# A change to a kernel

A Trainium2 kernel in Tile. Each change is traced through the code before it is run; then its result is given, and at the end why.

## The inputs

From the reference program:

~~~python
D_MODEL = 1024
BATCH = 1
SEQ = 256
DEPTH = 2
GRID_W = 64
CTX_LEN = 256
N_MIXERS = 2
N_ATT_LAYERS = (DEPTH + 1) // 2
N_MLSTM_LAYERS = DEPTH // 2
ATT_HEADS = 8
ATT_KV_HEADS = 2
ATT_GROUP = ATT_HEADS // ATT_KV_HEADS
ATT_HEAD_DIM = D_MODEL // ATT_HEADS
ROPE_PAIRS_PER_AXIS = ATT_HEAD_DIM // 4
ROPE_THETA = 10000.0
Q_BLOCK = 128
MLSTM_HEADS = 4
MLSTM_V_DIM = D_MODEL // MLSTM_HEADS
MLSTM_QK_DIM = MLSTM_V_DIM // 2
MLSTM_CONV_W = 3
MLSTM_CHUNK = 64
D_FF = 2816
N_MOD = 9
DEEPNORM_ALPHA = (2.0 * DEPTH) ** 0.25
DEEPNORM_BETA = (8.0 * DEPTH) ** -0.25
LN_EPS = 1e-5
RMS_EPS = 1e-6
kernel_name = "hybrid_gqa_mlstm_macaron_dit"
_drawn_inputs = setup_inputs
def setup_inputs(seed: int = 0) -> dict:
    key = jax.random.key(seed)
    ks = jax.random.split(key, 24)
    D = D_MODEL
    HQK = MLSTM_HEADS * MLSTM_QK_DIM
    HV = MLSTM_HEADS * MLSTM_V_DIM
    att_cols = (ATT_HEADS + 2 * ATT_KV_HEADS) * ATT_HEAD_DIM
    ml_cols = 2 * HQK + HV + D + 4 * MLSTM_HEADS
    def nrm(k, shape, scale):
        return jax.random.normal(k, shape, jnp.float32) * scale
    forget_b = jnp.linspace(3.0, 6.0, MLSTM_HEADS, dtype=jnp.float32)
    gnoise = nrm(ks[15], (N_MLSTM_LAYERS, 4, MLSTM_HEADS), 0.1)
    gate_b = gnoise + jnp.stack([jnp.zeros_like(forget_b), forget_b, jnp.zeros_like(forget_b), forget_b], axis=0)[None]
    return {
        "x": nrm(ks[0], (BATCH, SEQ, D), 1.0),
        "c": nrm(ks[1], (BATCH, D), 1.0),
        "ctx": nrm(ks[2], (BATCH, CTX_LEN, D), 1.0),
        "c_ctx": nrm(ks[3], (D,), 1.0),
        "ada_w": nrm(ks[4], (DEPTH, D, N_MOD * D), 0.5 * D ** -0.5),
        "ada_b": nrm(ks[5], (DEPTH, N_MOD * D), 0.02),
        "ln_g": 1.0 + nrm(ks[6], (DEPTH, 3, D), 0.02),
        "ln_b": nrm(ks[7], (DEPTH, 3, D), 0.02),
        "ffn_w_in": nrm(ks[8], (DEPTH, 2, D, 2 * D_FF), D ** -0.5),
        "ffn_w_out": nrm(ks[9], (DEPTH, 2, D_FF, D), DEEPNORM_BETA * D_FF ** -0.5),
        "att_w_in": nrm(ks[10], (N_ATT_LAYERS, D, att_cols), D ** -0.5),
        "att_q_gain": 1.0 + nrm(ks[11], (N_ATT_LAYERS, ATT_HEAD_DIM), 0.02),
        "att_k_gain": 1.0 + nrm(ks[12], (N_ATT_LAYERS, ATT_HEAD_DIM), 0.02),
        "att_w_out": nrm(ks[13], (N_ATT_LAYERS, D, D), DEEPNORM_BETA * D ** -0.5),
        "ml_w_in": nrm(ks[14], (N_MLSTM_LAYERS, D, ml_cols), D ** -0.5),
        "ml_gate_b": gate_b.reshape(N_MLSTM_LAYERS, 4 * MLSTM_HEADS),
        "ml_conv_w": nrm(ks[16], (N_MLSTM_LAYERS, MLSTM_CONV_W, 2 * HQK), MLSTM_CONV_W ** -0.5),
        "ml_conv_b": nrm(ks[17], (N_MLSTM_LAYERS, 2 * HQK), 0.02),
        "ml_norm_g": 1.0 + nrm(ks[18], (N_MLSTM_LAYERS, D), 0.02),
        "ml_w_out": nrm(ks[19], (N_MLSTM_LAYERS, D, D), DEEPNORM_BETA * D ** -0.5),
    }
def setup_inputs(seed=0):
    import zlib
    import numpy as np
    out = dict(_drawn_inputs(seed))
    spreads = {}
    factors = {'ctx': 3.983,
     'ada_b': 6.562,
     'att_q_gain': 23.268,
     'att_k_gain': 28.307,
     'ml_conv_b': 8.0,
     'ml_norm_g': 47.761}
    for name, (base, spread) in spreads.items():
        noise = np.random.default_rng([zlib.crc32(name.encode()), seed]).standard_normal(out[name].shape)
        drawn = base * np.exp(spread * noise) if base else spread * noise
        out[name] = __import__('jax').numpy.asarray(drawn.astype(out[name].dtype))
    for name, factor in factors.items():
        out[name] = (out[name] * factor).astype(out[name].dtype)
    return out
~~~

## The kernel

This version passes the check below. Parts that the changes do not touch are left out, as marked.

~~~python
import math
from contextlib import ExitStack
import numpy as np
import concourse.bass as bass
import concourse.tile as tile
from concourse import mybir
F32 = mybir.dt.float32
F32R = mybir.dt.float32r
BF16 = mybir.dt.bfloat16
I32 = mybir.dt.int32
AF = mybir.ActivationFunctionType
ALU = mybir.AluOpType
AX = mybir.AxisListType
PSUM = bass.MemoryType.PSUM
P = 128
D = 1024
ND = D // P
T = 512
TL = 256
LAT = (0, 256)
CTX = (256, 512)
BOTH = (0, 512)
NF = 22
NFH = 11
ALPHA = (2.0 * 2) ** 0.25
LINE = 16
BLOCK = 64
SH = 16
SHM = 48
LN_EPS = 1e-5
RMS_EPS = 1e-6
HEADS = 8
MH = 4
QK_SCALE = 128.0 ** -0.5
BIG = 1.0e30
RAW = 3
WB = 7
NSTART = 4
PEDOT = {0: (0, 1), 1: (1,), 2: (1,), 4: (1,), 6: (1,)}
WARM = 5
EIGHTH = (2, 4)
FILLED = {6: (0, 1, 2), 7: (3, 4, 5)}
LEAD = 4
TAIL = 4
ATTU = 4
HELD = 2
OUTAT = {18: (0,), 19: (1,), 21: (2,), 23: (3,), 25: (4,), 26: (5,)}
AHEAD = 3
S1B = 5
SQPE = ()
SQA = (7,)
APD = (4, 5, 6, 7)
APA = (0, 1, 2, 3, 4, 5, 6, 7)
QB = 2
SCALE = ('gpsimd', 'vector', 'vector')
FINE = 4
FINE0 = 1
FINEATT = 6
RAWU = 3
MLU = 3
OAT = (2, 3, 4, 5, 6, 7, 7, 8)
RAWSTEP = {(0, 7): 'v', (1, 4): 'r'}
RAWX = 1
FAFTER = 2
LAG = 2
TURNAT = {3: 0, 5: 1, 9: 1, 12: 0}
QAHEAD = 1
SUMSAT = 4
FLIP = 56
BESIDE = {1: (), 2: (2, 3)}
PIECES = 4
DOTS = {
    1: {**{("in", j): 2 for j in range(11)}, **{("out", 0, d): 2 if d < 2 else 1 for d in range(4)}, **{("out", 1, d): 1 for d in range(4)}},
    2: {**{("in", j): 2 for j in range(4)}, **{("in", j): 3 if j < 9 else 2 for j in range(4, 11)}, **{("out", 0, d): 2 if d < 3 else 0 for d in range(4)},
        **{("out", 1, d): 2 if d < 3 else 1 for d in range(4)}},
}
TAILSTEP = {(0, 3, 1): 'bmccccccc', (1, 0, 2): 'c', (1, 0, 6): 'v', (1, 1, 9): 'rxxxxxxxx'}
MTAILSTEP = {(0, 7, 0): 'bmccccccc', (1, 0, 3): 'c', (1, 1, 0): 'v', (1, 6, 0): 'r', (1, 7, 0): 'xxxxxxxx'}
LASTROW = 9
LASTK = 6
MLASTSTEP = {(0, 7, 3): 'bmccccccc'}
LEADSTEP = {
    1: {(0, 0): 'mcccccccc', (2, 1): 'v', (2, 5): 'rxxxxxxxx'},
    2: {(0, 5): 'mcccccccc', (2, 0): 'v', (2, 5): 'rxxxxxxxx'},
}
ATTSTEP = {(1, 1): 'mcccccccc', (3, 6): 'v', (5, 0): 'rxxxxxxxx'}
MLSTEP = {(1, 0): 'mcccccccc', (3, 4): 'v', (3, 7): 'rxxxxxxxx'}
MIXAT = 20
MLLEAD = 7
FILL = (-1, -1, 1, 7)
POOLD = (2, 3, 4, 5)
POOLA = (0, 1, 2, 3, 4, 5, 6)
MAGIC = float(0x5F3759DF - (1 << 22))
V_ADAB = 0
V_LNG = 144
V_LNB = 192
V_CONVW = 240
V_CONVB = 264
V_NORMG = 272
V_GATEB = 280
V_GAIN = 284
V_N = 320
C_ID = 0
C_MASK = 128
C_ROPE = C_MASK + 2 * TL
C_N = C_ROPE + 4 * P
def part_k(part, k):
    return k // 4 * 8 + part * 4 + k % 4
class Stream:
    def __init__(self, b, chunks, sh=0):
        self.b, self.chunks, self.kept = b, chunks, (None, None)
        self.sh = sh if callable(sh) else lambda c: sh
    def __call__(self, i, w=P):
        c, o = divmod(i * P, 1024)
        if self.kept[0] != c:
            self.kept = (c, self.b.chunk(self.chunks[c], self.sh(c)))
        h, l = self.kept[1]
        return h[:, o : o + w], l[:, o : o + w]
class Keep(Stream):
    def __init__(self, b, chunks, sh=0, seen=None):
        super().__init__(b, chunks, sh)
        self.all = dict([seen.kept]) if seen else {}
    def __call__(self, i, w=P):
        c, o = divmod(i * P, 1024)
        if c not in self.all:
            self.all[c] = self.b.chunk(self.chunks[c], self.sh(c))
        h, l = self.all[c]
        return h[:, o : o + w], l[:, o : o + w]
class Body:
    def __init__(self, ctx, tc, a, out):
        self.tc, self.nc, self.a, self.out = tc, tc.nc, a, out
        self.n = 0
        self.sp = ctx.enter_context(tc.tile_pool(name="sp", bufs=1))
        self.pp = ctx.enter_context(tc.tile_pool(name="pp", bufs=1, space=PSUM))
        self.later, self.running = [], []
        self.fence = {}
        self.fine = False
        self.nraw, self.spare = 0, None
    def t(self, shape, dt=F32, tag=None, bufs=None, pool=None):
        self.n += 1
        kw = {"bufs": bufs} if bufs else {}
        return (pool or self.sp).tile(list(shape), dt, name=f"t{self.n}", tag=tag or f"u{self.n}", **kw)
    def tmp(self, w=512):
        return self.t([P, 512], tag="tmp", bufs=6)[:, :w]
    def small(self, w=16):
        return self.t([P, 16], tag="small", bufs=18)[:, :w]
    def mm(self):
        return self.t([P, 512], tag="mm", bufs=6, pool=self.pp)
    def ps(self):
        return self.t([P, 512], tag="ps", bufs=2, pool=self.pp)
    def raw(self, src):
        self.nraw += 1
        if self.spare and self.nraw % (RAW + 1) == 0:
            r = self.t([P, 1024], tag="rawx", bufs=1, pool=self.spare)
        else:
            r = self.t([P, 1024], tag="raw", bufs=RAW)
        self.nc.sync.dma_start(r, src)
        return r
    def pair(self, dt=F32R, sh=0, n=1024):
        w = self.t([P, 2 * 1024 + BLOCK], dt, tag="w", bufs=WB)
        return [w[:, i * 1024 + sh : i * 1024 + sh + n] for i in range(2)]
    def chunk(self, src, sh=0):
        r = self.raw(src)
        h, l = self.pair(sh=sh)
        self.split(r, h, l)
        return h, l
    def split(self, x, h, l):
        self.behind(self.nc.scalar.copy(h, x))
        n = 1 if x.shape[-1] != 1024 else FINE if self.fine else FINE0
        for i in range(n):
            c = slice(i * 1024 // n, (i + 1) * 1024 // n)
            xs, hs, ls = (x, h, l) if n == 1 else (x[:, c], h[:, c], l[:, c])
            self.behind(self.nc.vector.tensor_tensor(out=ls, in0=xs, in1=hs.bitcast(F32), op=ALU.subtract))
    def behind(self, ins):
        last = self.fence.get(ins.ins.engine)
        if last is not None:
            edge = mybir.DependencyInfo(mybir.DependencyClass.NoSync, mybir.DependencyReason.DATA)
            self.tc.add_manual_dep(ins.ins, last.ins.name, edge, reason="behind the start")
    def mm3(self, out, w, x, first, last, pin=False, group=True):
        (wh, wl), (xh, xl) = w, x
        mm = lambda *k, **kw: self.nc.tensor.matmul(*k, skip_group_check=not group, **kw)
        ins = mm(out, wh, xh, start=first, stop=False)
        if pin:
            self.pin(ins)
        mm(out, wh, xl, start=False, stop=False)
        mm(out, wl, xh, start=False, stop=last)
    def x(self, d, g):
        return self.xh[:, d, g[0] : g[1]], self.xl[:, d, g[0] : g[1]]
    def rsqrt(self, v, w, eps, scale=1.0):
        x = self.small(w)
        self.nc.vector.tensor_scalar(x, v, 0.5 * scale, 0.5 * eps, ALU.mult, ALU.add)
        return self.rsqrt_half(x, w)
    def rsqrt_half(self, x, w, pin=lambda ins: ins):
        V = self.nc.vector
        y, z, u = self.small(w), self.small(w), self.small(w)
        pin(V.tensor_scalar(y.bitcast(I32), x.bitcast(I32), -0.5, MAGIC, ALU.mult, ALU.add))
        pin(V.scalar_tensor_tensor(z, y, 2.0, y, ALU.mult, ALU.mult))
        pin(V.tensor_tensor(out=z, in0=z, in1=x, op=ALU.mult))
        pin(V.scalar_tensor_tensor(u, z, 10.0 / 3.0, z, ALU.subtract, ALU.mult))
        pin(V.scalar_tensor_tensor(y, u, 5.0, y, ALU.add, ALU.mult))
        pin(V.tensor_tensor(out=z, in0=y, in1=y, op=ALU.mult))
        pin(V.scalar_tensor_tensor(z, z, 27.0 / 512.0, x, ALU.mult, ALU.mult))
        pin(V.scalar_tensor_tensor(y, z, 0.5625, y, ALU.subtract, ALU.mult, reverse0=True))
        return y
    def setup(self):
# ... lines 206 to 209 left out
        self.mean1, self.half = col[:, 1:2], col[:, 3:4]
        self.ones, self.mean, self.most = (col[:, i : i + 1].broadcast_to([P, P]) for i in range(3))
        self.h = self.t([P, ND, T])
        self.xh = self.t([P, ND, T + BLOCK], F32R)
# ... lines 214 to 219 left out
    def silu_c(self):
        pool = ExitStack()
        self.n += 1
        p = pool.enter_context(self.tc.tile_pool(name=f"cp{self.n}", bufs=1, side="right"))
        self.cp = p
        self.cb = self.t([P, 2, D], pool=p)
        return pool
    def silu_load(self, pin=lambda ins: ins):
        for v in range(2):
            pin(self.nc.sync.dma_start(self.cb[:, v, :], self.a["c2"][v : v + 1, :].broadcast_to([P, D])))
    def silu_all(self):
        pool = self.silu_c()
        self.silu_load()
        self.silu()
        return pool
    def silu(self, pin=lambda ins: ins):
        for v in range(2):
            pin(self.nc.scalar.activation(self.cb[:, v, :], self.cb[:, v, :], AF.Silu))
    def setup_rest(self):
        nc, a = self.nc, self.a
        n = 4 * ND + 2
        first = self.cols[:, LINE : LINE + n]
        self.pin(nc.sync.dma_start(first, a["first"]))
        self.ct = first[:, : 2 * ND].rearrange("p (d v) -> p d v", d=ND)
        self.pin(nc.scalar.activation(first[:, : 2 * ND], first[:, : 2 * ND], AF.Silu))
        self.b01 = first[:, 2 * ND : 4 * ND].rearrange("p (c d) -> p d c", c=2)
        self.two = first[0:2, 4 * ND : n]
        one = first[:, 3 * ND : 4 * ND]
        nc.vector.tensor_scalar(one, one, 1.0, None, ALU.add)
    def setup_last(self):
        self.pin(self.nc.sync.dma_start(self.vec, self.a["vec"]))
        self.pin(self.nc.sync.dma_start(self.ident, self.a["const"][:, C_ID : C_ID + P]))
    def ada_load(self, layer, dt):
        if (layer, dt // ND) not in self.mod:
            self.mod[layer, dt // ND] = self.t([P, 2, ND])
        r = self.t([P, 1024], tag="ada", bufs=PIECES, pool=self.cp)
        self.nc.sync.dma_start(r, self.a["ada_w"][layer, dt])
        return r
    def ada_dot(self, r, layer, dt, v, pin=True):
        nc = self.nc
        to = self.mod[layer, dt // ND][:, v, dt % ND : dt % ND + 1]
        ins = nc.vector.scalar_tensor_tensor(
            self.tmp().bitcast(BF16), r, 1.0, self.cb[:, v, :], ALU.mult, ALU.mult, accum_out=to
        )
        if pin:
            self.pin(ins)
    def ada(self, layer, dt, vecs=(0, 1)):
        r = self.ada_load(layer, dt)
        for v in vecs:
            self.ada_dot(r, layer, dt, v)
    def flush(self):
        while self.waiting:
            r, layer, dt, vecs = self.waiting.pop(0)
            for v in vecs:
                self.ada_dot(r, layer, dt, v)
    def modv(self):
        return self.t([P, 2, ND], tag="modv", bufs=12)
    def mod_part(self, layer, ch, vs, ds):
        c = V_ADAB + layer * 72 + ch * 8
        n = vs.stop - vs.start
        return self.mod[layer, ch][:, vs, ds], self.vec[:, None, c + ds.start : c + ds.stop].broadcast_to([P, n, ds.stop - ds.start])
    def shift_(self, layer, ch, vs=slice(0, 2), ds=slice(0, ND), o=None):
        o = self.modv() if o is None else o
        m, b = self.mod_part(layer, ch, vs, ds)
        self.nc.vector.tensor_tensor(out=o[:, vs, ds], in0=m, in1=b, op=ALU.add)
        return o
    def scale1(self, layer, ch, vs=slice(0, 2), ds=slice(0, ND), o=None):
        o = self.modv() if o is None else o
        m, b = self.mod_part(layer, ch, vs, ds)
        self.nc.vector.scalar_tensor_tensor(o[:, vs, ds], m, 1.0, b, ALU.add, ALU.add)
        return o
    def half_gate(self, layer, ch, n=2):
        o = self.shift_(layer, ch, slice(0, n))
        self.nc.vector.tensor_scalar(o[:, :n], o[:, :n], 0.5, None, ALU.mult)
        return o
    def ln_cols(self, layer, i):
        c = layer * 24 + i * 8
        return self.vec[:, V_LNG + c : V_LNG + c + 8], self.vec[:, V_LNB + c : V_LNB + c + 8]
    def ln_mod(self, layer, i, mod, n=2):
        V = self.nc.vector
# ... lines 300 to 302 left out
        V.tensor_scalar(ab[:, 1], b, ALPHA, None, ALU.mult)
        ml, ch = mod
        s = self.scale1(ml, ch + 1, slice(0, n))
        sh = self.shift_(ml, ch, slice(0, n))
        gb = [x[:, None, :].broadcast_to([P, n, ND]) for x in (g, b)]
        d = self.modv()
        V.tensor_tensor(out=d[:, :n], in0=s[:, :n], in1=gb[1], op=ALU.mult)
        V.tensor_tensor(out=d[:, :n], in0=d[:, :n], in1=sh[:, :n], op=ALU.add)
        V.tensor_tensor(out=s[:, :n], in0=s[:, :n], in1=gb[0], op=ALU.mult)
        return ab, s, d
    def add_sum(self, g, d):
        t0, t1 = g
        if d == ND - 1 and g == LAT:
            return
        if d == 0:
            self.s1[g] = self.t([P, TL], tag="s1", bufs=S1B)
            return
        s = self.s1[g]
        self.nc.vector.tensor_tensor(out=s, in0=self.h[:, 0, t0:t1] if d == 1 else s, in1=self.h[:, d, t0:t1], op=ALU.add)
    def pin(self, ins):
        return self.tc.keep_in_program_order(ins)
    def advance(self, i):
        if next(self.running[i], self) is self:
            self.running.pop(i)
    def steps(self, text):
        for c in text:
            if c in "bB":
                self.running.append(self.begin(LAT if c == "b" else CTX))
            else:
                self.advance(len(self.running) - 1 if c.isupper() else 0)
    def norm(self, g, coef, keep=True, nxt=True, alone=False):
        nc, V, S = self.nc, self.nc.vector, self.nc.scalar
# ... lines 335 to 351 left out
        for d in range(ND):
# ... lines 353 to 355 left out
            if raw:
# ... lines 357 to 359 left out
                V.scalar_tensor_tensor(self.xl[:, d, TL:T], z, c, xh.bitcast(F32), ALU.mult, ALU.subtract)
            q = self.tmp(w)
            S.activation(q, z, AF.Square)
            if d in (SQA if alone else SQPE):
                sums[d] = q, q
                continue
            eng = nc.gpsimd if d in (POOLA if alone else POOLD) else V
            if eng not in sums:
                sums[eng] = q, None
# ... lines 369 to 379 left out
        for i in range(n):
            for k, (s2, _) in enumerate(sums.values()):
                mm(var[:, i : i + 1], cols(s2, i), self.half, start=k == 0, stop=k == len(sums) - 1)
        x = self.small(n)
        pin = self.pin
        if most:
            dl = self.ps()
            mm(dl[:, :w], self.mean, last, start=True, stop=True)
            c2 = self.small(n)
            for i in range(n):
                c = var[:, n + i : n + i + 1]
                V.tensor_scalar(c2[:, i : i + 1], c, c, -0.5, ALU.mult, ALU.mult)
            V.scalar_tensor_tensor(x, var[:, :n], 0.5 * LN_EPS, c2, ALU.add, ALU.add)
        else:
            V.tensor_scalar(x, var[:, :n], 0.5 * LN_EPS, None, ALU.add)
        r = self.rsqrt_half(x, n, pin)
        dg = self.tmp(w)
        pin(V.tensor_tensor(
            out=dg.rearrange("p (n f) -> p n f", n=n), in0=self.ident[:, None, :].broadcast_to([P, n, P]),
            in1=r[:, :, None].broadcast_to([P, n, P]), op=ALU.mult,
        ))
        if most:
            dls = self.t([P, TL], tag="dl", bufs=1)
            pin(V.tensor_copy(dls, dl[:, :w]))
            eng = [nc.gpsimd if d in (APA if alone else APD) else V for d in range(ND)]
            for d in range(ND):
                if eng[d] is not V:
# ... lines 407 to 417 left out
        for d in range(ND):
# ... lines 419 to 422 left out
            ab, c, e = coef()
            x = self.tmp(w)
            xh = self.xh[:, d, t0:t1]
            e = e[:, v, d : d + 1]
# ... lines 427 to 433 left out
    def modulate(self, z, d, g, c, e, eng):
        t0, t1 = g
        x = self.tmp(t1 - t0)
        xh = self.xh[:, d, t0:t1]
        self.nc.scalar.activation(xh, z, AF.Identity, bias=e, scale=c)
        self.nc.scalar.activation(x, z, AF.Identity, bias=e, scale=c)
        eng.tensor_tensor(out=self.xl[:, d, t0:t1], in0=x, in1=xh.bitcast(F32), op=ALU.subtract)
    def residual(self, n, pin=lambda ins: ins):
        for _ in range(min(n, len(self.later))):
            z, a, b, r = self.later.pop(0)
            if b is None:
                self.nc.scalar.activation(z, z, AF.Copy, scale=a)
            else:
                pin(self.nc.vector.scalar_tensor_tensor(z, z, a, r, ALU.mult, ALU.mult))
                self.nc.scalar.activation(z, z, AF.Identity, bias=b)
    def ffn_g(self, j, pa, pu, g, raw=False):
        nc, V = self.nc, self.nc.vector
# ... lines 451 to 454 left out
        gh, gl = self.gt[j]
        sl = self.tmp(n)
        if raw:
            rs, dr = self.raw_norm
            us = []
            for o in (pa, pu):
                c, u = self.small(2), self.tmp(n)
                V.tensor_copy(c, o[:, n : n + 2])
                V.tensor_tensor(out=u, in0=o[:, :n], in1=rs, op=ALU.mult)
# ... lines 464 to 472 left out
    def fast_operands(self, st):
        n = ND // 2 * TL
        x = self.t([P, 6 * n], F32R, pool=st)
        self.t([P, FLIP], pool=st)
        self.made = [[x[:, (2 * i + p) * n : (2 * i + p + 1) * n].rearrange("p (k f) -> p k f", f=TL) for p in range(2)] for i in range(3)]
    def fast_sums(self, i):
        V = self.nc.vector
        lo, up = slice(2 * i, 2 * i + 2), slice(ND // 2 + 2 * i, ND // 2 + 2 * i + 2)
        made = lambda k: [x[:, lo, :] for x in self.made[k]]
        def at(ks, g):
            return self.xh[:, ks, g[0] : g[1]], self.xl[:, ks, g[0] : g[1]]
        def whole(ks, g):
            o = self.tmp().rearrange("p (k f) -> p k f", k=2)
            h, l = at(ks, g)
            V.tensor_tensor(out=o, in0=h.bitcast(F32), in1=l.bitcast(F32), op=ALU.add)
            return o
        a, b = whole(lo, LAT), whole(lo, CTX)
        V.tensor_tensor(out=a, in0=a, in1=b, op=ALU.subtract)
        self.split(a, *at(lo, CTX))
        c = whole(up, CTX)
        V.tensor_tensor(out=b, in0=c, in1=b, op=ALU.subtract)
# ... lines 494 to 500 left out
        nc, V, S = self.nc, self.nc.vector, self.nc.scalar
# ... lines 502 to 528 left out
        def product(o, name, x, first, last):
            for k in range(ND // 2):
                c = slice(k * P, (k + 1) * P)
                self.mm3(o, [y[:, c] for y in w[name]], x(k), first and k == 0, last and k == ND // 2 - 1, group=False)
# ... lines 533 to 545 left out
        V.tensor_tensor(out=a, in0=a, in1=yv, op=ALU.add)
# ... lines 547 to 550 left out
        V.tensor_tensor(out=a, in0=a, in1=u, op=ALU.mult)
        gh, gl = self.gt[j] = tuple(self.t([P, self.gw], F32R, tag=k, bufs=self.gn, pool=self.gp) for k in ("gh", "gl"))
        self.split(a, gh, gl)
    def ffn(self, layer, s, gate, groups, side, start=None, cpool=None):
        nc, V = self.nc, self.nc.vector
# ... lines 556 to 558 left out
        with self.tc.tile_pool(name=f"ffn{li}", bufs=1) as gp:
# ... lines 560 to 564 left out
            def unit_in(j, w, g, steps={}, ks=range(ND), ps=None, xs={}):
                n = g[1] - g[0]
                pa, pu = ps or (self.mm(), self.mm())
                for k in ks:
                    for part, o in ((0, pa), (1, pu)):
                        self.mm3(o[:, :n], w(part_k(part, k)), xs.get(k) or self.x(k, g), k == 0, k == ND - 1)
                    self.steps(steps.get((j, k), ""))
                if ks[-1] < ND - 1:
                    return pa, pu
                self.ffn_g(j, pa, pu, g)
# ... lines 575 to 590 left out
            for hf in range(2):
# ... lines 592 to 634 left out
                for d in range(body):
                    if cpool and not hf and d == SUMSAT:
# ... lines 637 to 640 left out
                        st = more.enter_context(self.tc.tile_pool(name=f"st{self.n}", bufs=1, side="right"))
# ... lines 642 to 654 left out
    def ffn_last(self, layer, gate):
        nc, V, S, a = self.nc, self.nc.vector, self.nc.scalar, self.a
        pin = self.pin
        w_in = a["ffn_in"][layer * 2 + 1]
        with self.tc.tile_pool(name="ffnl", bufs=1) as gp:
# ... lines 660 to 666 left out
            def unit_in(j, g, steps={}):
                n = g[1] - g[0]
                w, pa, pu = stream(j), self.mm(), self.mm()
                for k in range(ND):
                    for part, o in ((0, pa), (1, pu)):
                        self.mm3(o[:, :n], w(part_k(part, k)), self.x(k, g), k == 0, k == ND - 1)
                    self.steps(steps.get((j, k), ""))
                return pa, pu
# ... lines 675 to 710 left out
            def weights(k):
                r, m = self.raw(a["ffn_last"][k]), self.small(1)
                V.scalar_tensor_tensor(r, r, 1.0, row, ALU.mult, ALU.mult, accum_out=m)
                V.tensor_scalar(m, m, -1.0 / D, None, ALU.mult)
                h, l = ws[k] = self.pair()
                S.activation(h, r, AF.Identity, bias=m)
                V.scalar_tensor_tensor(l, r, m, h.bitcast(F32), ALU.add, ALU.subtract)
            def products(k, tt, blocks):
                gs = [x[:, tt * P : (tt + 1) * P] for x in self.gt[k]]
                for g, w in ((0, 0), (0, 1), (1, 0)):
                    for o, i, n, k0, k1 in blocks:
                        pin(nc.tensor.matmul(
                            o, gs[g], ws[k][w][:, i : i + n], start=k == k0 and g == w == 0, stop=k == k1 - 1 and g == 1,
                        ))
# ... lines 725 to 763 left out
    def mix_unit(self, gate, groups, d, w, g, base, ks, total, steps={}):
        t0, t1 = g
        y = self.mm()
        for i, k in enumerate(ks):
            self.mm3(y[:, : t1 - t0], w(base + i), self.x(k, g), i == 0, i == len(ks) - 1)
            self.steps(steps.get((int(g == CTX), d, i), ""))
        self.mix_sum(gate, groups, d, y, g, total)
    def mix_sum(self, gate, groups, d, y, g, total):
        V = self.nc.vector
        t0, t1 = g
        for gg in groups:
            if gg[0] >= t0 and gg[1] <= t1:
                v = 0 if gg[0] == 0 else 1
                z = self.h[:, d, gg[0] : gg[1]]
                V.scalar_tensor_tensor(z, y[:, gg[0] - t0 : gg[1] - t0], gate[:, v, d : d + 1], z, ALU.mult, ALU.add)
                if total:
                    self.add_sum(gg, d)
    def token_product(self, o, ws, w, tt, step=lambda k: None, ks=range(ND)):
        c = slice(tt * P, (tt + 1) * P)
        mm = self.nc.tensor.matmul
        for k in ks:
            wh, wl = ws(k * w // P, w)
            mm(o, self.xh[:, k, c], wh, start=k == 0, stop=False)
            mm(o, self.xh[:, k, c], wl, start=False, stop=False)
            mm(o, self.xl[:, k, c], wh, start=False, stop=k == ND - 1)
            step(k)
    def attention(self, gate, side):
        nc, V, S, a = self.nc, self.nc.vector, self.nc.scalar, self.a
        with self.tc.tile_pool(name="att", bufs=1) as gp:
# ... lines 793 to 802 left out
            def part(blk, tt, step=lambda k: None, ks=range(ND)):
                if blk not in ws:
                    ws[blk] = Keep(self, [a["att_in"][blk, i] for i in range(2)], SHM)
                if blk % 2 == 0 and ks[0] == 0:
                    acc[blk // 2, tt] = self.mm()
                o = acc[blk // 2, tt]
                self.token_product(o[:, blk % 2 * TL : (blk % 2 + 1) * TL], ws[blk], TL, tt, step, ks)
            def evac(blk, tts):
# ... lines 811 to 821 left out
                for i in range(n):
                    for j, (q, o) in enumerate(zip(qs, os)):
                        S.activation(q[:, i, :], o[:, i, :], AF.Copy, scale=r[:, j * n + i : j * n + i + 1])
                m = 4 // len(tts)
                return [lambda i=i: turn(blk, tts, i, min(m, n - i), qs) for i in range(0, n, m)]
            def turn(blk, tts, i, m, qs):
                w, c = len(tts) * P, slice(tts[0] * P, (tts[-1] + 1) * P)
                h0 = (blk - 1) * 4 + i
                tp = self.ps()
# ... lines 831 to 834 left out
                if tts[0] == 0:
                    tab = tabs[0 if blk else 1]
                    u, x = (self.tmp(m * w).rearrange("p (k f) -> p k f", f=w) for _ in range(2))
                    cs = [tab[:, k, None, :].broadcast_to([P, m, w]) for k in range(2)]
                    V.tensor_tensor(out=u, in0=tp, in1=cs[0], op=ALU.mult)
                    for k in range(2):
                        r, q = slice(k * 64, k * 64 + 64), slice(64 - k * 64, P - k * 64)
                        V.tensor_tensor(out=x[r], in0=tp[q], in1=cs[1][q], op=ALU.mult)
                    o = qT[:, h0 : h0 + m, c] if blk else u
# ... lines 844 to 852 left out
            def queries(hd):
                if hd < HEADS:
                    qs[hd] = [t([P, T], F32R, tag=k, bufs=QB) for k in ("qh", "ql")]
                    self.split(qT[:, hd, :], *qs[hd])
            def scores(hd, i):
# ... lines 858 to 867 left out
                V.tensor_reduce(mx, s.rearrange("p (n f) -> p n f", n=n), AX.X, ALU.min)
                e = self.tmp()
                for j in range(n):
                    S.activation(
# ... lines 872 to 913 left out
            def turns(n, most=2):
                for _ in range(most):
                    if wait and wait[0][0] <= n:
                        wait.pop(0)[1]()
            def done(n, blk, tts, lag=LAG):
                wait.extend((n + lag + i, f) for i, f in enumerate(evac(blk, tts)))
            n = 0
            for tiles in ((0, 1), (2, 3)):
                assert len(self.running) == (tiles == (0, 1))
                for blk in range(3):
                    for tt in tiles:
# ... lines 925 to 944 left out
            for tt in range(2):
                for blk in (4, 5):
# ... lines 947 to 949 left out
                    if (blk, tt) == (4, 1):
                        turns(n + LAG, len(wait))
                        queries(0)
                    turns(n)
            done(0, 2, (0, 1))
            def rest(n):
                for tt in (2, 3):
                    if FILL[tt] == n:
                        part(4, tt)
                        part(5, tt)
                        done(0, 2, (tt,))
                if n in TURNAT:
                    wait.pop(TURNAT[n])[1]()
            subs = [(hd, i) for hd in range(HEADS) for i in range(3)]
            es, pt = [], []
            for n in range(max(len(subs) + AHEAD, MIXAT + ND)):
                if n < len(subs):
                    hd, i = subs[n]
                    if i == QAHEAD:
                        queries(hd + 1)
                    es.append(scores(*subs[n]))
                if AHEAD <= n < len(subs) + AHEAD:
                    values(*subs[n - AHEAD], es[n - AHEAD], pt)
                rest(n)
# ... lines 974 to 995 left out
    def mlstm(self, gate, side):
        nc, V, S, a = self.nc, self.nc.vector, self.nc.scalar, self.a
        with self.tc.tile_pool(name="ml", bufs=1) as gp:
            t = lambda shape, dt=F32, **k: self.t(shape, dt, pool=gp, **k)
            raw = self.tmp(4 * P)
            nc.sync.dma_start(raw, a["const"][:, C_MASK : C_MASK + 4 * P])
            mask, unit, two = t([P, 2, P], F32R), t([P, P], F32R), t([P, 64], F32R)
# ... lines 1003 to 1011 left out
            def product(w, i, g, o=None, step=lambda k: None):
                o = self.mm() if o is None else o
                c = slice(0, TL) if g == LAT else slice(*g)
                for k in range(ND):
                    self.mm3(o[:, c], w(i * ND + k), self.x(k, g), k == 0, k == ND - 1)
                    step(k)
                return o
            def conv(o, n, c, out):
                cw = lambda j: self.vec[:, V_CONVW + j * 8 + c : V_CONVW + j * 8 + c + 1]
                y = self.tmp(n * TL)
                S.activation(y, o[:, : n * TL], AF.Identity, bias=self.vec[:, V_CONVB + c : V_CONVB + c + 1], scale=cw(1))
                y3, o3 = (x.rearrange("p (n f) -> p n f", n=n) for x in (y, o[:, : n * TL]))
                V.scalar_tensor_tensor(y3[:, :, 1:TL], o3[:, :, 0 : TL - 1], cw(0), y3[:, :, 1:TL], ALU.mult, ALU.add)
                V.scalar_tensor_tensor(y3[:, :, 0 : TL - 1], o3[:, :, 1:TL], cw(2), y3[:, :, 0 : TL - 1], ALU.mult, ALU.add)
                S.activation(out, y, AF.Silu)
# ... lines 1027 to 1038 left out
            for n, (ws, i, to) in enumerate(jobs):
# ... lines 1040 to 1045 left out
                if n == MH:
                    rows = [t([P, 2, TL], k[1], tag=k[0], bufs=2) for k in (("ewc", F32), ("pch", F32R), ("pcl", F32R)) for _ in range(2)]
                    rows = [(x if x.dtype == F32 else x.bitcast(F32)).rearrange("p n f -> p (n f)") for x in rows]
                    gs = rows.pop(0)
                    S.activation(gs, o, AF.Identity, bias=self.vec[:, V_GATEB : V_GATEB + 1], scale=1.0)
                    columns = self.gate_rows(gs, t, *rows)
                else:
                    conv(o, 2, MH + i, kT[:, i, :])
# ... lines 1054 to 1058 left out
            def values(blk, tt):
                o = self.mm()
                self.token_product(o, w_v[blk], 512, tt)
                h = vh[:, tt, 2 * blk : 2 * blk + 2, 0:TL]
                o2 = o.rearrange("p (n f) -> p n f", n=2)
                S.copy(h, o2)
                wait.append((vl(tt, 2 * blk, 2), o2, h))
                if blk and tt != 2:
                    while wait:
                        l, o2, h = wait.pop(0)
                        V.tensor_tensor(out=l, in0=o2, in1=h.bitcast(F32), op=ALU.subtract)
# ... lines 1070 to 1080 left out
            def inner(hd, dr):
# ... lines 1082 to 1091 left out
                c = self.ps().rearrange("p (n m f) -> p n m f", n=2, m=2)
                cm = self.cm.rearrange("p (n f) -> p n f", n=2)[:, :, None, :].broadcast_to([P, 2, 2, P])
                nc.tensor.matmul(c, two[:, row : row + 1].broadcast_to([P, P]), cm, start=True, stop=False)
                c = c.rearrange("p n m f -> p (n m) f")
                nc.tensor.matmul(c[:, 0::3, :], unit, mask[:, dr : dr + 1, :].broadcast_to([P, 2, P]), start=False, stop=True)
                e = t([P, 2, TL], tag="ewc", bufs=2)
                for i in range(2):
# ... lines 1099 to 1105 left out
                for s in range(2):
                    ks = slice(dr, 4, 2) if s == dr else slice(3 * s, 3 * s + 1)
                    n, f0 = (2, 0) if s == dr else (1, s * P)
                    e = t([P, TL], tag="ew", bufs=2)[:, f0 : f0 + n * P]
# ... lines 1110 to 1115 left out
            def outer(hd, dr, pw, hs):
                row = dr * 32 + hd
                for tt in range(2):
                    o = self.mm()
                    ks = [2, 3] + ([0, 1][: tt + 1] if dr == 0 else [0, 1][tt:])
                    for i, s in enumerate(ks):
# ... lines 1122 to 1124 left out
                        mm(o[:, :TL], h, vl(s, hd)[:, 0, :], start=False, stop=False)
                        mm(v2, l, vh[:, s, hd, : TL + 2], start=False, stop=i == len(ks) - 1)
                    dn, rn = self.small(1), self.small(1)
                    V.scalar_tensor_tensor(dn, o[:, TL : TL + 1], o[:, TL + 1 : TL + 2], self.em[:, tt, row : row + 1], ALU.max, ALU.max)
# ... lines 1129 to 1145 left out
            def gated(hd, hs):
                tp = self.ps()
                for tt in range(2):
                    for vv in range(2):
                        nc.tensor.transpose(tp[:, vv * TL + tt * P : vv * TL + (tt + 1) * P], hs[tt][:, vv * P : (vv + 1) * P], self.ident)
                for vv in range(2):
                    d = 2 * hd + vv
                    V.scalar_tensor_tensor(
                        sg[:, d, :], tp[:, vv * TL : (vv + 1) * TL], self.vec[:, V_NORMG + d : V_NORMG + d + 1], sg[:, d, :], ALU.mult, ALU.mult
                    )
            units = [(hd, dr) for hd in range(MH) for dr in range(2)]
            pws, hss = {}, {hd: [None, None] for hd in range(MH)}
            for n in range(len(units) + 3):
                if 0 < n < ND:
                    w_o(n * ND)
                if n < len(units):
                    pws[n] = inner(*units[n])
                if n < 2:
                    values(1, n)
                if 1 <= n <= len(units):
                    hd, dr = units[n - 1]
                    outer(hd, dr, pws[n - 1], hss[hd])
                for i in [i for i in range(ND) if OAT[i] == n]:
                    o = product(w_o, i, LAT)
                    S.activation(sg[:, i, :], o[:, :TL], AF.Tanh, scale=0.5)
                    nc.gpsimd.tensor_scalar(sg[:, i, :], sg[:, i, :], 0.5, 0.5, ALU.mult, ALU.add)
                if n >= 3 and n % 2:
                    hd = (n - 3) // 2
# ... lines 1174 to 1190 left out
    def gate_rows(self, gs, t, ng, ex, lf, sm, kd):
        nc, V, S = self.nc, self.nc.vector, self.nc.scalar
# ... lines 1193 to 1198 left out
        V.scalar_tensor_tensor(lf, gs[64:P], 0.0, ng[64:P], ALU.min, ALU.subtract)
        nc.gpsimd.memset(sm, 0.0)
        F, B = slice(0, 4), slice(32, 36)
        def scan(out, x, init, op):
            V.tensor_tensor_scan(out, x, x, init, op, ALU.bypass)
# ... lines 1204 to 1207 left out
        V.tensor_tensor(out=kd[:, TL:T], in0=gs[0:64, TL:T], in1=sm[:, TL:T], op=ALU.add)
        V.tensor_tensor(out=kd[:, 0:TL], in0=gs[0:64, 0:TL], in1=sm[:, 0:TL], op=ALU.subtract)
# ... lines 1210 to 1212 left out
        V.tensor_tensor(out=m1[F], in0=sm[F, TL : TL + 1], in1=lf[F, TL : TL + 1], op=ALU.add)
        V.tensor_tensor(out=m1[B], in0=sm[B, T - 1 : T], in1=lf[B, T - 1 : T], op=ALU.add)
        V.tensor_tensor(out=m0, in0=m0, in1=m1, op=ALU.max)
        cm = self.tmp(TL)[0:64]
        nc.gpsimd.memset(cm, 0.0)
        scan(cm[F], kd[F, 0:TL], m0[F], ALU.max)
        scan(cm[B][:, ::-1], kd[B, 0:TL][:, ::-1], m0[B], ALU.max)
        em = t([64, TL])
        V.tensor_tensor(out=em, in0=sm[:, 0:TL], in1=cm, op=ALU.add)
        S.activation(em, em, AF.Exp, scale=-1.0)
        self.cm = t([P, TL], F32R)
        S.copy(self.cm[0:64], cm)
        V.tensor_tensor(out=self.cm[64:P], in0=cm, in1=self.cm[0:64].bitcast(F32), op=ALU.subtract)
        def columns():
            tp = self.ps()
            for i, x in enumerate([kd[:, i * P : (i + 1) * P] for i in range(4)] + [em[:, i * P : (i + 1) * P] for i in range(2)]):
                self.pin(nc.tensor.transpose(tp[:, i * 64 : (i + 1) * 64], x, self.ident[0:64, 0:64]))
            kt = t([P, 6, 64])
            V.tensor_copy(kt, tp[:, : 6 * 64].rearrange("p (n f) -> p n f", f=64))
            self.kd, self.em = kt[:, 0:4], kt[:, 4:6]
        return columns
def start(b):
    nc, pin = b.nc, b.pin
    V, S = nc.vector, nc.scalar
    mm = lambda *k, **kw: pin(nc.tensor.matmul(*k, **kw))
    dma = lambda *k: pin(nc.sync.dma_start(*k))
    acc = [b.mm() for _ in range(6)] + [b.ps()]
    dots = b.ps()
    ec = b.cols[:, BLOCK:].rearrange("p (d c v) -> p d c v", d=ND, c=2)
    raws, blocks, ws, xs = {}, {}, {}, {}
    def load_dots(d):
        if d < ND:
            raws[d] = b.pair(F32)
            chs = PEDOT.get(d, ())
            for ch in range(2):
                if ch not in chs:
                    dma(raws[d][ch], b.a["ada_w"][0, ch * ND + d])
            blocks[d] = []
            for i, ch in enumerate(chs):
                r, n = raws[d][ch], len(chs) * P
                dma(r, b.a["ada_p"][list(PEDOT).index(d), i])
                blocks[d] += [r[:, k * n : (k + 1) * n] for k in range(ND // len(chs))]
    def load(d):
        if d < ND:
            dma(b.h[:, d, :], b.a["xt"][:, d, :])
            r = b.t([P, 1024], tag="raw", bufs=RAW)[:, : 7 * P]
            dma(r, b.a["start_in"][d][:, : 7 * P])
            ws[d] = [r] + b.pair(n=7 * P)
    def cast(d):
        pin(S.copy(ws[d][1], ws[d][0]))
    def first_by_pe():
        o, row = dots[0:2, :TL], b.tmp(TL)[0:2]
        for k in range(ND):
            mm(o, b.ct[:, k, :], blocks[0][k], start=k == 0, stop=k == ND - 1)
        pin(S.copy(row, o))
        for ch in range(2):
            mm(summed(0)[:, ch, :], row[:, ch * P : (ch + 1) * P], b.two, start=True, stop=True)
        biased(0, slice(0, 2), summed(0))
    def by_pe(d):
        for i, ch in enumerate(PEDOT.get(d, ())):
            for k in range(ND):
                mm(summed(d)[:, ch, :], blocks[d][k][:, i * P : (i + 1) * P], b.ct[:, k, :], start=k == 0, stop=k == ND - 1)
    def summed(d):
        return dots[:, TL + 4 * d : TL + 4 * d + 4].rearrange("p (c v) -> p c v", c=2)
    def moved(d):
        for ch in PEDOT.get(d, ()):
            pin(S.activation(ec[:, d, ch, :], summed(d)[:, ch, :], AF.Identity, bias=b.b01[:, d, ch : ch + 1]))
    def biased(d, chs, x):
        n = chs.stop - chs.start
        pin(V.tensor_tensor(out=ec[:, d, chs], in0=x[:, chs], in1=b.b01[:, d, chs, None].broadcast_to([P, n, 2]), op=ALU.add))
    def by_dve(d):
        chs = [ch for ch in range(2) if d < ND and ch not in PEDOT.get(d, ())]
        if chs:
            z = b.tmp().bitcast(BF16)
            for ch in chs:
                for v in range(2):
                    pin(V.scalar_tensor_tensor(z, raws[d][ch], 1.0, b.cb[:, v, :], ALU.mult, ALU.mult, accum_out=ec[:, d, ch, v : v + 1]))
            biased(d, slice(chs[0], chs[-1] + 1), ec[:, d])
    def modulated(d):
        jobs = []
        for v, g in enumerate((LAT, CTX)):
            z, x, xh = b.h[:, d, g[0] : g[1]], b.tmp(TL), b.xh[:, d, g[0] : g[1]]
            jobs.append((z, x, xh, ec[:, d, 0, v : v + 1], ec[:, d, 1, v : v + 1], b.xl[:, d, g[0] : g[1]]))
            b.later.append((z, ALPHA, None, None))
        for i in range(2):
            for v, (z, x, xh, e, c, _) in enumerate(jobs):
                o = x if i else xh
                if d == 0 and v and not i:
                    pin(V.tensor_scalar(o, z, c, e, ALU.mult, ALU.add))
                else:
                    last = pin(S.activation(o, z, AF.Identity, bias=e, scale=c))
        b.fence = {last.ins.engine: last} if d == ND - 1 else {}
        xs[d] = [(l, x, xh) for _, x, xh, _, _, l in jobs]
    def low(l, x, h):
        return pin(V.tensor_tensor(out=l, in0=x, in1=h.bitcast(F32), op=ALU.subtract))
    eighth = []
    def load_eighth():
        r = b.t([P, 1024], tag="raw", bufs=RAW)
        dma(r.rearrange("p (d f) -> p d f", d=ND), b.a["start_in"].rearrange("d p f -> p d f")[:, :, 7 * P :])
        eighth[:] = [r] + b.pair()
    def fill(d):
        c = slice(d * P, (d + 1) * P)
        for i, (w, x) in enumerate(((1, 0), (1, 1), (2, 0))):
            mm(dots, eighth[w][:, c], b.x(d, BOTH)[x], start=not d and not i, stop=d == ND - 1 and i == 2)
    def products(d, i):
        w, x = ((1, 0), (1, 1), (2, 0))[i]
        for n, o in enumerate(acc):
            mm(o, ws[d][w][:, n * P : (n + 1) * P], b.x(d, BOTH)[x], start=not d and not i, stop=d == ND - 1 and i == 2)
    load_dots(0)
    load(0)
    b.silu_load(pin)
    load_dots(1)
    load(1)
    load_dots(2)
    b.setup_last()
    for _ in range(WARM):
        mm(dots[:, :TL], b.ones, b.ones[:, None, :].broadcast_to([P, 2, P]), start=True, stop=True)
    first_by_pe()
    cast(0)
    modulated(0)
    low(ws[0][2], ws[0][0], ws[0][1])
    b.silu(pin)
    for d in range(ND):
        n = d + 1
        load(d + 2)
        load_dots(d + 3)
        if d == EIGHTH[0]:
            load_eighth()
        if n < ND:
            cast(n)
        if d == EIGHTH[1]:
            pin(S.copy(eighth[1], eighth[0]))
        if d:
            by_pe(n)
        for k in FILLED.get(d, ()):
            fill(k)
        products(d, 0)
        if not d:
            by_pe(n)
        for x in xs[d]:
            last = low(*x)
        if d < 2:
            by_dve(n)
        moved(n)
        if n < ND:
            modulated(n)
            low(ws[n][2], ws[n][0], ws[n][1])
        if d:
            by_dve(d + 2)
        if d == EIGHTH[1]:
            low(eighth[2], eighth[0], eighth[1])
        for i in range(1, 3):
            products(d, i)
    fill(ND - 2)
    fill(ND - 1)
    b.fence[last.ins.engine] = last
    for j in range(NSTART):
        b.ffn_g(j, *(acc + [dots])[2 * j : 2 * j + 2], BOTH)
def emit(ctx, tc, a, out):
    b = Body(ctx, tc, a, out)
    nc, V, S = b.nc, b.nc.vector, b.nc.scalar
    b.setup()
    b.setup_rest()
    cpool = b.silu_c()
    both2 = (0, 1)
    queue = [(0, p, both2) for p in range(16, 72)]
    later = [(1, p, both2) for p in range(40)] + [(1, p, (0,)) for p in range(40, 72)]
    made = {}
    def once(key, f):
        def get():
            if key not in made:
                made[key] = f()
            return made[key]
        return get
    def side(key, coef, keep=(True, True), nxt=True, alone=False, dots={}):
        def pop():
            for _ in range(3 if len(queue) > 40 else 2):
                if queue:
                    b.ada(*queue.pop(0))
        def some(n):
            b.flush()
            for _ in range(min(n, len(later))):
                layer, dt, vecs = later.pop(0)
                b.waiting.append((b.ada_load(layer, dt), layer, dt, vecs))
        get = once(key, coef)
        b.begin = lambda g: b.norm(g, get, keep[0 if g == LAT else 1], nxt, alone)
        s = {}
        for j in range(NF):
            s["in", j] = (lambda j=j: some(dots.get(("in", j), 0))) if dots else pop
        for d in range(ND):
            s["out", 0, d] = (lambda d=d: some(dots.get(("out", 0, d), 0))) if dots else pop
            s["out", 1, d] = lambda d=d: some(dots.get(("out", 1, d), 0))
        return s
    both = (LAT, CTX)
    b.ffn(0, 0, once("g0", lambda: b.half_gate(0, 2)), both, side("n0", lambda: b.ln_mod(0, 0, (0, 3))), start)
    assert not queue
    cpool.close()
# ... lines 1410 to 1412 left out
    cpool = b.ffn(1, 0, once("g2", lambda: b.half_gate(1, 2)), both, side("n3", lambda: b.ln_mod(1, 0, (1, 3)), (True, False), dots=DOTS[2]), cpool=cpool)
    assert not later, len(later)
    b.flush()
    cpool.close()
    b.mlstm(lambda: b.shift_(1, 5, slice(0, 1)), side("n4", lambda: b.ln_mod(1, 1, (1, 6), 1), alone=True))
    b.ffn_last(1, once("g3", lambda: b.half_gate(1, 8, 1)))
_OUT = (2, P, D)
def _layout(inputs):
    f = lambda n: np.asarray(inputs[n])
    A = {}
    xt = np.concatenate([f("x")[0], f("ctx")[0]], axis=0).T
    A["xt"] = xt.reshape(ND, P, T).transpose(1, 0, 2)
    A["c2"] = np.stack([f("c")[0], f("c_ctx")])
    w = f("ada_w")[0, :, : 2 * D].reshape(ND, P, 2, ND, P)
    part = lambda d, chs: w[:, :, list(chs), d].reshape(len(chs), -1, P, len(chs) * P).transpose(0, 2, 1, 3).reshape(-1, P, 1024)
    A["ada_p"] = np.stack([np.resize(part(d, chs), (2, P, 1024)) for d, chs in PEDOT.items()])
    A["ada_w"] = f("ada_w").transpose(0, 2, 1).reshape(2, 72, P, D)
    c2t = A["c2"].reshape(2, ND, P).transpose(2, 1, 0)
    bias = f("ada_b")[0, : 2 * D].reshape(2 * ND, P).T
    A["first"] = np.concatenate([c2t.reshape(P, 2 * ND), bias, np.eye(P, 2, dtype=np.float32)], axis=1)
# ... lines 1433 to 1483 left out
def kernel(**inputs):
# ... lines 1485 to 1489 left out
    for name, x in _layout(inputs).items():
        x = np.ascontiguousarray(x)
        arrays[f"in_{name}"] = x
        a[name] = nc.dram_tensor(f"in_{name}", x.shape, mybir.dt.from_np(x.dtype), kind="ExternalInput").ap()
    out = nc.dram_tensor("out_0_dram", _OUT, F32, kind="ExternalOutput").ap()
# ... lines 1495 to 1500 left out
~~~

## The check

Each version is built for the chip and then run in the instruction-level simulator with its race detector on. The run must end, and the outputs must be finite and agree with the reference within bounds. A version can fail by a data race, a semaphore race, a deadlock, NaN or inf, wrong values, a read of memory that it has not written, or a refusal by the build. The simulator fills memory that was never written with NaN and refuses most reads of bytes that still belong to an earlier tile. Tile gives a tile its slot at its first write; tiles of one tag take their slots in the order in which the code first writes them, while other ready work may be reordered; a deadlock over slots is found when the kernel is built.

## Change 1, to the kernel above

~~~diff
--- before.py
+++ after.py
@@ -36,7 +36,7 @@
 RAW = 3
 WB = 7
 NSTART = 4
-PEDOT = {0: (0, 1), 1: (1,), 2: (1,), 4: (1,), 6: (1,)}
+PEDOT = {0: (0, 1), 1: (1,), 2: (1,), 3: (1,), 4: (1,)}
 WARM = 5
 EIGHTH = (2, 4)
 FILLED = {6: (0, 1, 2), 7: (3, 4, 5)}
@@ -1280,14 +1280,15 @@
     def biased(d, chs, x):
         n = chs.stop - chs.start
         pin(V.tensor_tensor(out=ec[:, d, chs], in0=x[:, chs], in1=b.b01[:, d, chs, None].broadcast_to([P, n, 2]), op=ALU.add))
-    def by_dve(d):
+    def by_dve(d, *parts):
         chs = [ch for ch in range(2) if d < ND and ch not in PEDOT.get(d, ())]
-        if chs:
-            z = b.tmp().bitcast(BF16)
-            for ch in chs:
+        for i in parts:
+            if i < len(chs):
+                z, ch = b.tmp().bitcast(BF16), chs[i]
                 for v in range(2):
                     pin(V.scalar_tensor_tensor(z, raws[d][ch], 1.0, b.cb[:, v, :], ALU.mult, ALU.mult, accum_out=ec[:, d, ch, v : v + 1]))
-            biased(d, slice(chs[0], chs[-1] + 1), ec[:, d])
+                if i == len(chs) - 1:
+                    biased(d, slice(chs[0], chs[-1] + 1), ec[:, d])
     def modulated(d):
         jobs = []
         for v, g in enumerate((LAT, CTX)):
@@ -1318,20 +1319,24 @@
         w, x = ((1, 0), (1, 1), (2, 0))[i]
         for n, o in enumerate(acc):
             mm(o, ws[d][w][:, n * P : (n + 1) * P], b.x(d, BOTH)[x], start=not d and not i, stop=d == ND - 1 and i == 2)
+    rows = [(v, slice(i, i + T), b.tmp()) for v in range(2) for i in (0, T)]
+    for v, c, r in rows:
+        dma(r[::32, :], b.a["c2"][v : v + 1, c].broadcast_to([4, T]))
     load_dots(0)
     load(0)
-    b.silu_load(pin)
     load_dots(1)
     load(1)
     load_dots(2)
     b.setup_last()
+    for v, c, r in rows:
+        pin(V.stream_shuffle(b.cb[:, v, c], r, [0] * 32))
+    b.silu(pin)
     for _ in range(WARM):
         mm(dots[:, :TL], b.ones, b.ones[:, None, :].broadcast_to([P, 2, P]), start=True, stop=True)
     first_by_pe()
     cast(0)
     modulated(0)
     low(ws[0][2], ws[0][0], ws[0][1])
-    b.silu(pin)
     for d in range(ND):
         n = d + 1
         load(d + 2)
@@ -1342,25 +1347,26 @@
             cast(n)
         if d == EIGHTH[1]:
             pin(S.copy(eighth[1], eighth[0]))
-        if d:
+        if d > 1:
             by_pe(n)
         for k in FILLED.get(d, ()):
             fill(k)
         products(d, 0)
-        if not d:
-            by_pe(n)
         for x in xs[d]:
             last = low(*x)
         if d < 2:
-            by_dve(n)
+            by_pe(n)
+            by_dve(n, 0, 1)
+        else:
+            by_dve(n, 1)
         moved(n)
         if n < ND:
             modulated(n)
             low(ws[n][2], ws[n][0], ws[n][1])
-        if d:
-            by_dve(d + 2)
         if d == EIGHTH[1]:
             low(eighth[2], eighth[0], eighth[1])
+        if d:
+            by_dve(d + 2, 0)
         for i in range(1, 3):
             products(d, i)
     fill(ND - 2)
~~~

### Trace

1. Hunks in order.
- `PEDOT`: key 6 goes, key 3 comes; touches `ada_p` rows, `blocks`, `raws`, and the `summed(d)` columns of the PSUM tile `dots`.
- `by_dve(d, *parts)`: one channel per part, one `tmp` tile per part, bias after the last channel; writes `ec[:, d]`.
- New `rows`: four `tmp` tiles, each loaded on partitions `::32`; `silu_load` removed.
- Four `stream_shuffle` into `b.cb`; `b.silu` moves ahead of the warm-up.
- Loop: `by_pe(n)` early for d>1, late for d<2; new `by_dve` schedule.

2. Is every `ec[:, d, ch]` written and biased once before `modulated(d)`? DVE channels: d=1..4 have chs=[0]; d=5,6,7 have chs=[0,1].
- n=0: `first_by_pe` writes both channels.
- Trip 0: `by_pe(1)`, `by_dve(1,0,1)` (i=0 is last, biased; i=1 skipped), `moved(1)`, `modulated(1)`.
- Trip 1: the same for 2; then `by_dve(3,0)` with bias.
- Trip 2: `by_pe(3)`; `by_dve(3,1)` skipped; `moved(3)`; `by_dve(4,0)` with bias.
- Trip 3: `by_pe(4)`, `moved(4)`; `by_dve(5,0)`, no bias.
- Trip 4: `by_dve(5,1)` biases channels 0:2, then `modulated(5)`; `by_dve(6,0)`.
- Trip 5: `by_dve(6,1)`, `by_dve(7,0)`. Trip 6: `by_dve(7,1)`; `by_dve(8,0)` has empty chs. Trip 7: both empty.
Coverage is complete with a single bias each. `raws[d+2]` was loaded on trip d-1 by `load_dots(d + 3)`. `_layout` builds `ada_p` from `PEDOT.items()`, and `list(PEDOT).index(d)` follows it; five keys remain.

3. Does `by_pe` break the `fill` group in `dots`? `fill(0)` opens with `start` on trip 6 and covers the whole bank. The last `by_pe` with work is `by_pe(4)` on trip 3, and `moved(4)` reads it on that trip. `summed(3)` is columns 268:272, `summed(4)` 272:276. Each group opens with `start=k == 0` and closes at k=7 before the next opens. The Trainium skill, "PSUM — Partial Sum Buffer", states that such a start clears the bits of the bank but not the data, so earlier sums stay readable. No group is open across another's start.

4. Slots of tag `w`, WB=7. First writes in code order: raws0, raws1, raws2 (DMA), ws0 (`cast(0)`), then per trip raws(d+3) and ws(n), with eighth after ws5 on trip 4.
- Trip 0: raws3, ws1 make six tiles. Trip 1: raws4 is the seventh; ws2 needs a free slot, and raws0 was last read in `first_by_pe`.
- Trip 2: raws5 takes raws1 (done trip 0); ws3 takes ws0. At that point raws2, raws3, raws4, raws5, ws2, ws3 live: six, with ws1 finishing.
- Trip 3: raws3 now lives until `by_pe(3)` on trip 2. Live: raws4, 5, 6, ws3, ws4: five.
- Trip 4: raws5, 6, 7, ws4, ws5, eighth: six. ws3's readers are `products(3, ·)`, earlier in the code.
- Trip 5: raws6, raws7, ws5, ws6, eighth: five.
Every new tile finds a slot whose readers come earlier in the code, so no cycle forms here.

5. Slots of tag `tmp`, six. The four `rows` take four at their DMAs and are released by the shuffles, which depend on those DMAs. `row` in `first_by_pe` is fifth. `modulated(0)` writes two `x` tiles: the sixth, and one freed by a shuffle. On a later trip: two `x` of d, released by `low(*x)`, one z of `by_dve(n,1)`, two `x` of n, one z of `by_dve(d+2,0)`. The long-lived pair is released by Vector instructions placed before the next z is written. At most five are live.

6. The new DMA: `dma(r[::32, :], ...broadcast_to([4, T]))`. The slices are 0:512 and 512:1024 of a 1024-wide `c2` row; the shape is [4, 512] on both sides. The destination names partitions 0, 32, 64, 96 through dim 0, each element once, and the source repeats. The Trainium skill, "DMA: Bandwidth & Descriptors", says the partition comes from dim 0 and that a source may repeat; the fault it warns of concerns later dims. Whether a step of 32 in dim 0 is accepted, the Trainium skill does not say.

7. Who writes the bytes that the shuffle reads? `V.stream_shuffle(b.cb[:, v, c], r, [0] * 32)` takes `r`, the full [128, 512] tile, as its input operand. Under that tile's name only the DMA of step 6 writes, and it covers 4 of 128 partitions. No memset of `r` appears in the diff. The mask selects lane 0 of each 32-way group, so the values delivered would be the written ones, and `cb` would equal the old broadcast. The access pattern still names 124 unwritten partitions per tile.

8. What do those bytes hold? `rows` are the first `tmp` tiles of `start`. `setup_rest` and `silu_c` take none. Lines of `setup` and `ffn` before the call to `start` are left out, so an earlier tenant of the slots cannot be shown. If the slots are fresh they hold NaN fill. The check lists a read of memory not written as a failure in its own right, and the operand read covers such memory on every schedule. If the simulator judged only the selected lanes, the NaN would be dropped by the mask and the output would be right. The check is worded on reads, and the operand as written spans all 128 partitions.

9. Neighbours and ordering. On Vector, the shuffles follow the `tensor_scalar` of `setup_rest` and precede `biased(0)`. They wait on the first four sync DMAs, which wait on nothing. On Scalar, `silu` now precedes `S.copy(row, o)` and waits only on the shuffles, so the pinned order has no backward edge. Each shuffle has one SBUF input starting at partition 0. The removed `silu_load` carried only the DMA writes of `cb`; Tile now orders `silu` behind both shuffles of each v, and `by_dve` behind `silu`. On trip 1 `by_pe(2)` moves after `products(1,0)`; `moved(2)` follows it in code and is serialized on the bank by Tile.

10. Weighing. Coverage, PSUM groups, slot counts and ordering close in steps 2 to 5 and 9. The open item is the shuffle's input, which names 124 partitions that nothing has written under that tile, on every schedule and near the start of the run. A refusal of the strided DMA at build is possible but has no support in the printed lines. A pass needs the unselected lanes of fresh slots to be tolerated. The forecast is a read of unwritten memory at the first `stream_shuffle`, with a pass as the close alternative.

Verdict before the run: it reads memory that it has not written, or goes out of bounds (chance of passing: 40 in 100).

### Result

The version read memory that it had not written, or went out of bounds.

~~~text
RuntimeError: Attempt to read data for sbuf tensor t17_89 (id: 13) accessed memory that's partially uninitialized
~~~

## Why change 1 failed

Another version passed the same check. Against the failing version:

~~~diff
--- before.py
+++ after.py
@@ -1321,7 +1321,9 @@
             mm(o, ws[d][w][:, n * P : (n + 1) * P], b.x(d, BOTH)[x], start=not d and not i, stop=d == ND - 1 and i == 2)
     rows = [(v, slice(i, i + T), b.tmp()) for v in range(2) for i in (0, T)]
     for v, c, r in rows:
-        dma(r[::32, :], b.a["c2"][v : v + 1, c].broadcast_to([4, T]))
+        pin((V, nc.gpsimd)[v].memset(r, 0.0))
+    for v, c, r in rows:
+        pin(S.dma_start(r[::32, :], b.a["c2"][v : v + 1, c].broadcast_to([4, T])))
     load_dots(0)
     load(0)
     load_dots(1)
~~~

Each tile in `rows` is a [128, 512] `tmp` tile whose only write is `dma(r[::32, :], ...broadcast_to([4, T]))`, which covers partitions 0, 32, 64 and 96. `V.stream_shuffle(b.cb[:, v, c], r, [0] * 32)` then names the whole of `r` as its input, so 124 of 128 partitions are read unwritten. The message states the fault: a read of memory that is "partially uninitialized" is refused; it says nothing of the mask. It names `t17_89` but no instruction; that the tile is one of `rows`, read by its shuffle, follows from the repair below, whose only added writes go to those tiles. These lines are new; the removed `silu_load` wrote all 128 partitions of `b.cb` by DMA.

The repair adds `memset(r, 0.0)` on every tile of `rows` ahead of the DMA, so every byte the shuffle names has a writer. Moving the DMA to `S.dma_start` adds no written byte and likely does not bear on the fault (not run apart). If `[0] * 32` copies lane 0 of each 32-way group, the zeros never reach `b.cb` and the memset only satisfies the check. On that reading only the checker objects, but the Trainium skill ("VectorE: DVE Perf Modes") calls the shuffle a 32-way permute without defining the mask, so the chip case is not proven.

The trace in hindsight. Steps 7 and 8 decided it: 4 of 128 partitions written, whole tile read.

Step 5 is false in "released by Vector instructions placed before the next z is written": on trips 1 to 5 the z of `by_dve(d + 2, 0)` is written while the two `x` of `modulated(n)` still wait for `low(*x)` on the next trip. That makes three live tiles in program order, so its bound of five is loose but not exceeded.

Step 4 wrongly lists raws2 as live on trip 2: its last readers, `by_pe(2)` and `by_dve(2, 0, 1)`, are on trip 1, so five tiles are live there in code order and not six. Step 9 calls the four DMAs of `rows` the first on sync, but `setup_rest` pins the DMA of `a["first"]` ahead of them. Neither slip bears on the fault.

Step 8 rested on left-out lines of `setup` and `ffn` and on a guess about how the simulator judges masked lanes; the message, with the repair, settles that unwritten lanes of the operand count even where the mask does not select them. Step 6's doubt is settled for the build: the dim-0 step of 32 built, and the passing version keeps it.

To carry over. When a change fills only some partitions of a tile (such as `r[::32, :]`) and hands the whole tile to `stream_shuffle`, compare the partitions the input operand names with those written under that tile: the simulator refuses the read even if the mask uses only written lanes.
